# A change to a kernel

A Trainium2 kernel in raw Bass. Each change is traced through the code before it is run; then its result is given, and at the end why.

## The inputs

From the reference program:

~~~python
D_MODEL = 1024
BATCH = 1
SEQ = 2048
DEPTH = 1
N_MIXERS = 2
NORM_EPS = 1e-6
GLA_HEADS = 4
GLA_DK = D_MODEL // 2
GLA_DV = D_MODEL
GLA_DK_HEAD = GLA_DK // GLA_HEADS
GLA_DV_HEAD = GLA_DV // GLA_HEADS
GLA_RANK = 16
GLA_TAU = 16.0
GLA_CHUNK = 64
GLA_IN = 2 * GLA_DK + GLA_DV + GLA_RANK + GLA_DV
DSW_HEADS = 16
DSW_HEAD_DIM = D_MODEL // DSW_HEADS
DSW_WIDTH = DSW_HEADS * DSW_HEAD_DIM
DSW_GROUPS = ((128, 1), (512, 4), (2048, 16))
N_GROUPS = len(DSW_GROUPS)
DSW_IN = N_GROUPS * 3 * DSW_WIDTH + DSW_WIDTH
REL_BUCKETS = 32
REL_MAX_DIST = 2048
CTX_LEN = 256
GRID_W = 64
D_MIX = D_MODEL
D_ATTN = D_MIX // 2
D_CONV = D_MIX - D_ATTN
HEAD_DIM = 64
N_Q_HEADS = D_ATTN // HEAD_DIM
N_KV_HEADS = 2
GROUP = N_Q_HEADS // N_KV_HEADS
ROPE_AXIS_DIM = HEAD_DIM // 2
ROPE_THETA = 10000.0
Q_BLOCK = 128
CONV_WIDTH = 31
CONV_PAD = (CONV_WIDTH - 1) // 2
EPS = 1e-6
Q_LO, Q_HI = 0, D_ATTN
K_LO, K_HI = Q_HI, Q_HI + N_KV_HEADS * HEAD_DIM
D_IN = ZC_HI
def setup_inputs(seed=0):
    out = dict(first_inputs(seed))
    for name, value in second_inputs(seed + 1).items():
        if name != "x":
            out[name + "_2"] = value
    return out
def setup_inputs(seed=0):
    import zlib
    import numpy as np
    out = dict(_drawn_inputs(seed))
    spreads = {}
    factors = {'ctx_2': 8.0,
     'b_mod_2': 4.063,
     'norm_w_2': 3.521,
     'q_norm_w_2': 8.0,
     'k_norm_w_2': 8.0,
     'conv_b_2': 8.0,
     'conv_ln_w_2': 4.416,
     'conv_ln_b_2': 8.0,
     'b_pw_2': 8.0}
    for name, (base, spread) in spreads.items():
        noise = np.random.default_rng([zlib.crc32(name.encode()), seed]).standard_normal(out[name].shape)
        drawn = base * np.exp(spread * noise) if base else spread * noise
        out[name] = __import__('jax').numpy.asarray(drawn.astype(out[name].dtype))
    for name, factor in factors.items():
        out[name] = (out[name] * factor).astype(out[name].dtype)
    return out
~~~

## The kernel

This version passes the check below. Parts that the changes do not touch are left out, as marked.

~~~python
from contextlib import ExitStack
import numpy as np
import concourse.bass as bass
from concourse import mybir
F32 = mybir.dt.float32
F32R = mybir.dt.float32r
U32 = mybir.dt.uint32
ALU = mybir.AluOpType
ACT = mybir.ActivationFunctionType
AX_X = mybir.AxisListType.X
ds = bass.ds
P = 128
SEQ, D = 2048, 1024
KT = D // P
TB = 512
NB = SEQ // TB
NT = TB // P
EPS = 1e-6
UP = 1
GLA_H, GLA_DK, GLA_DV, RANK, CHUNK = 4, 128, 256, 16, 64
# ... lines 21 to 23 left out
COL_Q, COL_K, COL_V, COL_ZA, COL_A, COL_G, COL_ZC = 0, 512, 640, 768, 1280, 1792, 2304
IN2_COLS = ([c for i in range(4) for c in (COL_A + P * i, COL_G + P * i)] + [COL_Q + P * i for i in range(4)] + [COL_K, COL_V]
            + [COL_ZA + P * i for i in range(4)] + [COL_ZC + P * i for i in range(4)])
VROWS = {}
# ... lines 28 to 30 left out
        VROWS[name] = (at, n)
# ... lines 32 to 39 left out
def pools(nc, ctx, phase):
    def sb(name, shape, dt=F32):
        return ctx.enter_context(nc.sbuf_tensor(f"{phase}_{name}", shape, dt))
    def ps(name, shape, dt=F32):
        return ctx.enter_context(nc.psum_tensor(f"{phase}_{name}", shape, dt))
    made = []
    starters = (nc.sync, nc.scalar, nc.vector, nc.gpsimd, nc.tensor)
    def sem(name):
        made.append(nc.alloc_semaphore(f"{phase}_{name}"))
        starters[len(made) % len(starters)].sem_inc(made[-1], UP)
        return made[-1]
    ctx.callback(lambda: clear(nc, made))
    return sb, ps, sem
def modulation(nc, d, keep):
    with ExitStack() as ctx:
        sb, ps, sem = pools(nc, ctx, "mod")
        SLOTS, WC = 4, 512
# ... lines 57 to 63 left out
        bank = [ps(f"bank{i}", [2, WC]) for i in range(2)]
# ... lines 65 to 72 left out
        cols, modv, gains, ident = keep["cols"], keep["modv"], keep["gains"], keep["ident"]
# ... lines 74 to 77 left out
        with nc.Block() as block:
            @block.sync
            def _(sp):
                for n in range(2 * NS):
                    w = d["ada_w"] if n < NS else d["w_mod_2"]
                    if n >= SLOTS:
                        sp.wait_ge(slab_used, UP + n - SLOTS + 1)
                    sp.dma_start(wslab[n % SLOTS][:], w.rearrange("(k p) n -> p k n", p=P)[:, :, WC * (n % NS):WC * (n % NS + 1)]
                                 ).then_inc(slab_landed[n % SLOTS], 16)
            @block.scalar
            def _(act):
                act.dma_start(ident[:], d["ident"]).then_inc(consts_landed, 16)
                act.wait_ge(rows_clear, UP + 1)
                for name, (at, n) in VROWS.items():
                    if name in ("q_norm_w_2", "k_norm_w_2"):
                        for half in range(2):
                            act.dma_start(vrows[at:at + 1, 64 * half:64 * half + 64],
                                          d[name].rearrange("(r c) -> r c", r=1)).then_inc(rows_landed, 16)
                    else:
                        act.dma_start(vrows[at:at + n, :], d[name].rearrange("(r c) -> r c", c=P)).then_inc(rows_landed, 16)
                act.wait_ge(cols_copied, UP + 1)
                act.activation(ctan[:], cols[:, 0:24], ACT.Tanh, scale=0.5).then_inc(tanh_made, 1)
                for n in range(2 * NS):
                    m = n // NS
                    act.wait_ge(slab_used, UP + n + 1)
                    act.activation(rows[m][:, WC * (n % NS):WC * (n % NS + 1)], bank[n % 2][0:1 + m, :], ACT.Copy).then_inc(row_copied, 1)
            @block.tensor
            def _(pe):
                pe.wait_ge(consts_landed, UP + 16)
                pe.wait_ge(rows_landed, UP + 16 * (len(VROWS) + 2))
                pe.transpose(ps_cols[:], vrows[:], ident[:]).then_inc(cols_made, 1)
                pe.wait_ge(silu_made, UP + 1)
                def turn_rows(m, out):
                    pe.wait_ge(row_copied, UP + NS * (m + 1))
                    for j in range(3 * KT):
                        pe.transpose(out[:, j:j + 1] if m == 0 else out[:, j, :], rows[m][:, P * j:P * (j + 1)], ident[0:1 + m, 0:1 + m])
                for n in range(2 * NS):
                    m = n // NS
                    pe.wait_ge(slab_landed[n % SLOTS], UP + 16 * (n // SLOTS) + 16)
                    if n >= 2:
                        pe.wait_ge(row_copied, UP + n - 1)
                    for k in range(KT):
                        lhs = csil[:, k:k + 1] if m == 0 else csil[:].rearrange("p (v k) -> p k v", k=8)[:, k, 1:3]
                        last = pe.matmul(bank[n % 2][0:1 + m, :], lhs, wslab[n % SLOTS][:, k, :], start=(k == 0), stop=(k == KT - 1))
                    last.then_inc(slab_used, 1)
                    if n == NS:
                        turn_rows(0, ps_mod1)
                turn_rows(1, ps_mod2)
                pe.drain().then_inc(mods_made, 1)
            @block.vector
            def _(dve):
                dve.memset(vrows[:], 0.0).then_inc(rows_clear, 1)
                dve.wait_ge(cols_made, UP + 1)
                dve.tensor_copy(cols[:], ps_cols[:]).then_inc(cols_copied, 1)
                dve.wait_ge(tanh_made, UP + 1)
                dve.wait_ge(cols_copied, UP + 1)
                dve.scalar_tensor_tensor(csil[:], ctan[:], 1.0, cols[:, 0:24], ALU.add, ALU.mult).then_inc(mod_step, 1)
                dve.wait_ge(mod_step, UP + 1)
                dve.tensor_scalar(csil[:], csil[:], 0.5, None, ALU.mult).then_inc(silu_made, 1)
                dve.wait_ge(mods_made, UP + 1)
                dve.tensor_tensor(modv[:, 0, :], ps_mod1[:], col("ada_b"), ALU.add).then_inc(mod_step, 1)
                for v in range(2):
                    dve.tensor_tensor(modv[:, 1 + v, :], ps_mod2[:, :, v], col("b_mod_2"), ALU.add).then_inc(mod_step, 1)
                dve.wait_ge(mod_step, UP + 4)
                for v, w in enumerate(("norm_g", "norm_w_2", "norm_w_2")):
                    dve.scalar_tensor_tensor(gains[:, v, :], modv[:, v, 8:16], 1.0, col(w), ALU.add, ALU.mult).then_inc(mod_step, 1)
                dve.tensor_scalar(keep["half_gn"][:], col("gla_norm_g"), 0.5, None, ALU.mult).then_inc(mod_step, 1)
                dve.wait_ge(mod_step, UP + 8)
def newton_rsqrt(dve, y, v, t, step, n):
    dve.tensor_tensor(t, v, y, ALU.mult).then_inc(step, 1)
    dve.wait_ge(step, UP + n + 1)
    dve.scalar_tensor_tensor(t, t, -0.5, y, ALU.mult, ALU.mult).then_inc(step, 1)
    dve.wait_ge(step, UP + n + 2)
    dve.scalar_tensor_tensor(y, t, 1.5, y, ALU.add, ALU.mult).then_inc(step, 2)
# ... lines 152 to 159 left out
def gla_block(nc, d, keep):
# ... lines 161 to 169 left out
    with ExitStack() as ctx:
        sb, ps, sem = pools(nc, ctx, "gla")
        cols, modv, gains, ident = keep["cols"], keep["modv"], keep["gains"], keep["ident"]
# ... lines 173 to 187 left out
        w_hi = [sb(f"w_hi{s}", [P, KT, P], F32R) for s in range(3)]
        w_lo = [sb(f"w_lo{s}", [P, KT, P], F32R) for s in range(3)]
        w2_hi, w2_lo = sb("w2_hi", [P, KT, P], F32R), sb("w2_lo", [P, KT, P], F32R)
# ... lines 191 to 199 left out
        on = sb("on", [P, D])
# ... lines 201 to 217 left out
        x_landed, sq_sum, ms, rs_step, xn = (
            sem(n) for n in ("x_landed", "sq_sum", "ms", "rs_step", "xn"))
        xt, hf, h_hi, h_lo = sem("xt"), sem("hf"), sem("h_hi"), sem("h_lo")
        w_landed = [sem(f"w_landed{s}") for s in range(2)]
        pair_landed = [sem(f"pair_landed{s}") for s in range(3)]
# ... lines 223 to 227 left out
        vt, v_copied = sem("vt"), sem("v_copied")
# ... lines 229 to 234 left out
        xr_landed, xr_t, xr_copied, x1, sq, sq_added, sqs = (
# ... lines 236 to 245 left out
        with nc.Block() as block:
            @block.sync
            def _(sp):
# ... lines 249 to 253 left out
                def load_raw(n):
                    g, col0 = n // 4, P * (n % 4)
# ... lines 256 to 263 left out
                def load_pair(n):
                    j = n % NW
                    sp.wait_ge(proj, UP + n - 2)
                    if n < NW + 3:
                        sp.wait_ge(w_kept[n % 3], UP + 32 * (n // 3))
                    if n < 2 * NW:
                        sp.wait_ge(w_kept[j % 3], UP + 32 * (j // 3 + 1))
                    for part, tile in (("w1_hi", w_hi[n % 3]), ("w1_lo", w_lo[n % 3])):
                        sp.dma_start(tile[:].rearrange("p k n -> p (k n)").bitcast(F32), d[part][j]).then_inc(pair_landed[n % 3], 16)
# ... lines 273 to 281 left out
                    for part, tile in (("w2_hi", w2_hi), ("w2_lo", w2_lo)):
# ... lines 283 to 320 left out
            def _(pool):
# ... lines 322 to 360 left out
            def _(pe):
                def gemm(group, s, banks=G, first_wait=None, between=None):
                    m = group * 4 + s
                    hi, lo = w_hi[m % 3], w_lo[m % 3]
# ... lines 365 to 507 left out
            def _(act):
# ... lines 509 to 521 left out
                def squares_of_x(b, landed):
                    act.wait_ge(x_landed, UP + landed)
                    for t in range(NT):
                        if t:
                            act.wait_ge(sq_sum, UP + b * 4 + t)
                        act.activation(O[:].rearrange("p a b -> p (a b)"), xtok[:, t, :], ACT.Square,
                                       accum_out=xst[:, 0, t:t + 1]).then_inc(sq_sum, 1)
                def shift_x(b, chunks):
                    act.wait_ge(qs_dve, UP + b * 8)
                    act.wait_ge(qs_pool, UP + b * 8)
                    for c in chunks:
                        act.wait_ge(xt, UP + b * 8 + c + 1)
                        act.activation(turned_x(c), XB[c % 2][:], ACT.Identity, bias=modv[:, 0, c:c + 1],
                                       scale=gains[:, 0, c:c + 1]).then_inc(hf, 1)
# ... lines 536 to 563 left out
                for b in range(0, NB):
                    act.wait_ge(glr_done, UP + b + 1)
                    act.activation(glr_t[:], T[0][0:RANK, :], ACT.Copy).then_inc(glr_copied, 1)
                    for j in range(8):
# ... lines 568 to 570 left out
                        act.activation(qk[:, j // 4, j % 4, :], G[j % 2][:], ACT.Copy,
                                       scale=float(GLA_DK) ** -0.5 if j < 4 else 1.0).then_inc(proj_out, 1)
# ... lines 573 to 657 left out
            def _(dve):
# ... lines 659 to 703 left out
                for b in range(0, NB):
# ... lines 705 to 761 left out
                    def rest_of_y(c):
                        dve.wait_ge(y_hi, UP + b * 8 + c + 1)
                        dve.tensor_tensor(a_lo[:, c, :], xr[:, c, :], a_hi[:, c, :].bitcast(F32), ALU.subtract).then_inc(y_lo, 1)
# ... lines 765 to 769 left out
                    def add_squares(c):
                        dve.wait_ge(sq, UP + b * 8 + c + 1)
# ... lines 772 to 775 left out
                        dve.tensor_tensor(eb[:, 3, :], tmp[:, 0, :] if c == 1 else eb[:, 3, :], tmp[:, c % 2, :], ALU.add).then_inc(sq_added, 1)
                    def add_x(c):
                        dve.wait_ge(proj, UP + b * NW + NPROJ + c + 1)
                        dve.wait_ge(xr_copied, UP + b * 8 + c + 1)
                        dve.scalar_tensor_tensor(o_t[:, c, :], G[c % 2][:], modv[:, 0, 16 + c:17 + c], tmp[:, 2 + c % 2, :],
                                                 ALU.mult, ALU.add).then_inc(x1, 1)
# ... lines 782 to 793 left out
                dve.wait_ge(h1, UP + 8 * NB)
HD, NQH, NKV = 64, 8, 2
KEYS, CTX = SEQ + 256, 256
# ... lines 797 to 909 stand in the diff
    NCH = 4
    NTAP = NCH * TAPS
    TAPS_OF_TURN = [8] * 4 + [8] + [7] * 6 + [4, 5, 5, 2, 4, 4, 3, 3, 4, 4, 4]
    CARRIED = sum(TAPS_OF_TURN[:4])
    assert sum(TAPS_OF_TURN) == NTAP and sum(TAPS_OF_TURN[4:8]) <= NTAP // 2
    with ExitStack() as ctx:
        sb, ps, sem = pools(nc, ctx, "proj")
        cols, modv, gains, ident = keep["cols"], keep["modv"], keep["gains"], keep["ident"]
        u_hi = [sb(f"u_hi{i}", [P, KT, TB], F32R) for i in range(2)]
        u_lo = [sb(f"u_lo{i}", [P, KT, TB], F32R) for i in range(2)]
        hbuf = sb("hbuf", [P, KT, TB])
        w_hi = [sb(f"w_hi{s}", [P, KT, P], F32R) for s in range(RING)]
        w_lo = [sb(f"w_lo{s}", [P, KT, P], F32R) for s in range(RING)]
        UB = 2 * LAG
        conv_in = sb("conv_in", [P, NCH, UB + SEQ + PAD])
        CW = TB + LAG
        conv_acc = sb("conv_acc", [P, NCH, CW])
# ... lines 927 to 930 left out
        qraw = sb("qraw", [P, 6, TB])
        conv_rows = qraw[0:TAPS, 4, :]
# ... lines 933 to 936 left out
        G = [ps(f"bank_g{i}", [P, TB]) for i in range(2)]
        BN, BS, BR, BV, BQ = (ps(n, [P, TB]) for n in ("bank_n", "bank_s", "bank_r", "bank_v", "bank_q"))
        consts, cleared, conv_w_turned, conv_w_done = (sem(n) for n in ("consts", "cleared", "conv_w_turned", "conv_w_done"))
        pair_landed = [sem(f"pair_landed{s}") for s in range(RING)]
# ... lines 941 to 947 left out
        vt, v_out, v_stored, z_done = (sem(n) for n in ("vt", "v_out", "v_stored", "z_done"))
        z_stored = [sem(f"z_stored{i}") for i in range(2)]
        zout = sb("zout", [P, 2, TB])
        vraw = qraw[:, 5, :]
        vout = vraw.rearrange("p (t i) -> p t i", t=NT)
        hms, hrs, ht = sb("hms", [P, TB]), sb("hrs", [P, TB]), sb("ht", [P, TB])
        hsquare = (ht, hms)
# ... lines 955 to 960 stand in the diff
        def add_h(eng, b, k):
            eng.wait_ge(hsq, UP + b * KT + k + 1)
            if k > 1:
                eng.wait_ge(hadded, UP + b * (KT - 1) + k - 1)
            eng.tensor_tensor(hrs[:], hsquare[0][:] if k == 1 else hrs[:], hsquare[k % 2][:], ALU.add).then_inc(hadded, 1)
        def window(b):
            return CW if b == NB - 1 else TB
        nc.all_engine_barrier()
# ... lines 969 to 979 stand in the diff
                        sp.dma_start(dst[:], d[src][:, ds(b * TB, TB)]).then_inc(cs_landed, 16)
                    for j in range(NW):
                        if j == 4 and b:
                            sp.wait_ge(taps, UP + b * NTAP)
                            sp.dma_start(conv_y[:, 2:4, ds(b * TB, TB)], conv_acc[:, 2:4, 0:TB]).then_inc(conv_stored[1], 16)
                        if j == 17:
                            sp.wait_ge(taps, UP + b * NTAP + NTAP // 2)
                            sp.dma_start(conv_y[:, 0:2, ds((b + 1) * TB, window(b))], conv_acc[:, 0:2, 0:window(b)]).then_inc(conv_stored[0], 16)
# ... lines 988 to 990 left out
                        if j == 16:
                            sp.wait_ge(v_out, UP + b + 1)
                            sp.dma_start(vtok[:, ds(b * NT + CTX // P, NT), :], vout).then_inc(v_stored, 16)
                        if j >= 14:
# ... lines 995 to 997 left out
                            sp.dma_start(dst, zout[:, i % 2, :]).then_inc(z_stored[i % 2], 16)
                        if j >= 18:
                            for i in ((j - 18,) if j < NW - 1 else (3, 4)):
                                sp.wait_ge(q_done, UP + b * 5 + i + 1)
                                dst = (d["qt"][P * i:P * (i + 1), ds(b * TB, TB)] if i < 4 else
                                       d["kt"][:, ds(b * TB + CTX, TB)])
                                sp.dma_start(dst, qraw[:, i, :]).then_inc(q_stored, 16)
                sp.wait_ge(taps, UP + NB * NTAP)
                sp.dma_start(conv_y[:, 2:4, NB * TB:NB * TB + CW], conv_acc[:, 2:4, :]).then_inc(conv_stored[1], 16)
                for p in range(NCH // 2):
                    sp.wait_ge(conv_stored[p], UP + 16 * NB)
                sp.wait_ge(q_stored, UP + 16 * 5 * NB)
                sp.wait_ge(v_stored, UP + 16 * NB)
# ... lines 1011 to 1016 stand in the diff
                pool.memset(conv_in[:, :, 0:UB], 0.0).then_inc(cleared, 1)
                pool.memset(conv_in[:, :, UB + SEQ:UB + SEQ + PAD], 0.0).then_inc(cleared, 1)
                for b in range(NB):
                    for j in range(NW):
                        if 4 <= j < 4 + KT // 2 and b + 1 < NB:
                            if j == 4:
                                pool.wait_ge(u_done, UP + b * KT + KT)
                            for k in range(max(2 * (j - 4), 1), 2 * (j - 4) + 2):
                                add_h(pool, b + 1, k)
                        if 17 <= j < 22:
                            i = j - 17
                            if i == 0:
                                pool.wait_ge(cs_landed, UP + b * 32 + 32)
                            pool.wait_ge(q_rot, UP + b * 5 + i + 1)
                            pool.tensor_tensor(qraw[:, i, :], qraw[:, i, :], cos[:], ALU.mult).then_inc(q_cos, 1)
                            pool.wait_ge(q_sin, UP + b * 5 + i + 1)
                            pool.wait_ge(q_cos, UP + b * 5 + i + 1)
                            pool.tensor_tensor(qraw[:, i, :], qraw[:, i, :], qsin[:, i % 2, :], ALU.add).then_inc(q_done, 1)
            @block.tensor
            def _(pe):
                pe.wait_ge(consts, UP + 80)
                for c in range(4):
                    last = pe.transpose(BS[:, TAPS * c:TAPS * (c + 1)], conv_rows[:, P * c:P * (c + 1)], ident[0:TAPS, 0:TAPS])
                last.then_inc(conv_w_turned, 1)
                def sum_h(b):
# ... lines 1042 to 1053 stand in the diff
                                pe.wait_ge(u_done, UP + b * 8 + k + 1)
                            for n, (w, a) in enumerate(((hi, u_hi), (hi, u_lo), (lo, u_hi))):
                                last = pe.matmul(G[j % 2][:], w[:, k, :], a[half][:, k, :], start=(k == 0 and n == 0),
                                                 stop=(k == KT - 1 and n == 2))
                        last.then_inc(proj, 1)
                        if 9 <= j < 14:
# ... lines 1060 to 1063 left out
                            pe.matmul(BS[0:NHD, :], head_sum[:, i, :], qsq[:], start=(i == 0), stop=(i == 4)).then_inc(q_sum, 1)
                        if 15 <= j < 20:
# ... lines 1066 to 1068 left out
                            pe.matmul(BQ[:], head_spread[:, i, :], qrs[:], start=True, stop=True).then_inc(q_spread, 1)
                        if 16 <= j < 21:
                            i = j - 16
                            pe.wait_ge(q_n, UP + b * 5 + i + 1)
                            pe.wait_ge(q_sin, UP + b * 5 + i)
                            pe.matmul(BR[:], rot_t[:], qraw[:, i, :], start=True, stop=True).then_inc(q_rot, 1)
# ... lines 1075 to 1085 stand in the diff
                        turn(b, j)
            @block.scalar
            def _(act):
                def square_h(b, k):
                    if k >= 2:
                        act.wait_ge(hadded, UP + b * (KT - 1) + max(k - 2, 1))
                    act.activation(hsquare[k % 2][:], hbuf[:, k, :], ACT.Square).then_inc(hsq, 1)
                def rsqrt_h(b):
                    act.wait_ge(nms, UP + b + 1)
                    act.activation(hrs[:], hms[:], ACT.Ln).then_inc(nln, 1)
                    act.wait_ge(nln, UP + b + 1)
                    act.activation(hrs[:], hrs[:], ACT.Exp, scale=-0.5).then_inc(nrs0, 1)
                def load_pair(n):
# ... lines 1099 to 1109 stand in the diff
                    act.activation(u_hi[b % 2][:, k, :], hbuf[:, k, :], ACT.Identity, bias=modv[:, 1, k:k + 1]).then_inc(u_done_hi, 1)
                act.wait_ge(conv_w_turned, UP + 1)
                act.activation(conv_w[:].rearrange("p c k -> p (c k)"), BS[:, 0:4 * TAPS], ACT.Copy, scale=0.5).then_inc(conv_w_done, 1)
                act.wait_ge(conv_w_done, UP + 1)
                act.activation(spare[:], conv_w[:, 0, 0:1], ACT.Copy).then_inc(evac, 1)
# ... lines 1115 to 1122 stand in the diff
                            act.wait_ge(q_ln, UP + b + 1)
                            act.activation(qrs[:], qrs[:], ACT.Exp, scale=-0.5).then_inc(q_rs0, 1)
                        if 12 <= j < 12 + KT and b + 1 < NB:
# ... lines 1126 to 1133 left out
                        if b * NW + j + RING < NB * NW:
                            load_pair(b * NW + j + RING)
                        if j < 8:
# ... lines 1137 to 1140 left out
                            if j % 2 == 0:
                                act.activation(ga[:, j // 2 % 2, :], G[0][:], ACT.Copy).then_inc(evac, 1)
                            else:
                                act.activation(gt[:, j // 2 % 2, :], G[1][:], ACT.Tanh, scale=0.5).then_inc(evac, 1)
                        elif j < 13:
# ... lines 1146 to 1151 left out
                            act.activation(qsq[:], G[j % 2][:], ACT.Square).then_inc(q_sq, 1)
                            act.activation(qraw[:, i, :], G[j % 2][:], ACT.Copy).then_inc(evac, 1)
                        elif j == 13:
                            act.wait_ge(v_stored, UP + b * 16)
                            act.activation(vraw, G[j % 2][:], ACT.Copy).then_inc(evac, 1)
                        else:
# ... lines 1158 to 1162 left out
                            act.activation(ga[:, i % 2, :], G[j % 2][:], ACT.Copy).then_inc(zraw, 1)
                            act.activation(gt[:, i % 2, :], G[j % 2][:], ACT.Tanh, scale=0.5).then_inc(evac, 1)
                        if j == 9 and b + 1 < NB:
                            rsqrt_h(b + 1)
                        if j == 16:
                            act.wait_ge(vt, UP + b + 1)
                            act.activation(vout, BV[:].rearrange("p (t i) -> p t i", t=NT), ACT.Copy).then_inc(v_out, 1)
            @block.vector
            def _(dve):
                def mean_h(b):
                    dve.wait_ge(nsum, UP + b + 1)
                    dve.tensor_scalar(hms[:], BN[:], 1.0 / D, EPS, ALU.mult, ALU.add).then_inc(nms, 1)
                def rs_h(b):
                    dve.wait_ge(nrs0, UP + b + 1)
                    newton_rsqrt(dve, hrs[:], hms[:], ht[:], nstep, b * 4)
                    dve.wait_ge(nstep, UP + b * 4 + 4)
                def scale_h(b, k):
                    dve.scalar_tensor_tensor(hbuf[:, k, :], hbuf[:, k, :], gains[:, 1, k:k + 1], hrs[:], ALU.mult, ALU.mult).then_inc(hm, 1)
                def rest_u(b, k):
                    dve.wait_ge(u_done_hi, UP + b * 8 + k + 1)
                    dve.scalar_tensor_tensor(u_lo[b % 2][:, k, :], hbuf[:, k, :], modv[:, 1, k:k + 1], u_hi[b % 2][:, k, :].bitcast(F32),
                                             ALU.add, ALU.subtract).then_inc(u_done, 1)
                def tap(b, m):
                    c, k = m // (2 * TAPS) * 2 + m % 2, m % (2 * TAPS) // 2
                    src = conv_in[:, c, ds(b * TB + (UB - LAG - PAD + k), window(b))]
                    acc = conv_acc[:, c, 0:window(b)]
                    if k == 0:
                        dve.tensor_scalar(acc, src, conv_w[:, c, 0:1], None, ALU.mult).then_inc(taps, 1)
                    else:
# ... lines 1192 to 1199 stand in the diff
                    scale_h(0, k)
                    if k:
                        rest_u(0, k - 1)
# ... lines 1203 to 1205 left out
                for b in range(NB):
                    for j in range(NW):
                        if j < 8 and j % 2:
# ... lines 1209 to 1214 stand in the diff
                            dve.wait_ge(q_step, UP + b * 4 + 1)
                            dve.scalar_tensor_tensor(qt[:], qt[:], -0.5, qrs[:], ALU.mult, ALU.mult).then_inc(q_step, 1)
                            dve.wait_ge(q_step, UP + b * 4 + 2)
                            dve.scalar_tensor_tensor(qrs[:], qt[:], 1.5, qrs[:], ALU.add, ALU.mult).then_inc(q_step, 2)
                        if 16 <= j < 21:
                            i = j - 16
                            dve.wait_ge(q_spread, UP + b * 5 + i + 1)
                            at = at_qw if i < 4 else at_kw
                            dve.scalar_tensor_tensor(qraw[:, i, :], qraw[:, i, :], cols[:, at:at + 1], BQ[:], ALU.mult, ALU.mult).then_inc(q_n, 1)
                        if 17 <= j < 22:
# ... lines 1225 to 1232 left out
                            dve.tensor_tensor(qsin[:, i % 2, :], BR[:], sin[:], ALU.mult).then_inc(q_sin, 1)
# ... lines 1234 to 1241 left out
                        if j >= 14:
# ... lines 1243 to 1246 left out
                            dve.scalar_tensor_tensor(zout[:, i % 2, :], gt[:, i % 2, :], 1.0, ga[:, i % 2, :], ALU.add, ALU.mult).then_inc(z_done, 1)
# ... lines 1248 to 1250 left out
                        done = sum(TAPS_OF_TURN[:j])
# ... lines 1252 to 1261 left out
def attention(nc, d, keep):
# ... lines 1263 to 1275 left out
    with ExitStack() as ctx:
        sb, ps, sem = pools(nc, ctx, "att")
        ident = keep["ident"]
# ... lines 1279 to 1297 left out
        (v_landed, ones_landed, k_hi_done, k_lo_done, cleared, ones_row) = (
            sem(n) for n in ("v_landed", "ones_landed", "k_hi_done", "k_lo_done", "cleared", "ones_row"))
# ... lines 1300 to 1327 left out
        with nc.Block() as block:
            @block.sync
            def _(sp):
# ... lines 1331 to 1367 left out
            def _(pool):
                pool.memset(mz[:], 0.0).then_inc(cleared, 1)
                for g in range(NKV):
                    pool.wait_ge(k_hi_done, UP + g + 1)
                    pool.tensor_tensor(k_b[g][0:HD, :], k_raw[g][0:HD, :], k_a[g][0:HD, :].bitcast(F32), ALU.subtract).then_inc(k_lo_done, 1)
                def body(i, s, g, before, after):
                    need(pool, den_sum, i - 1)
                    for j in range(1, POOL_ADDS + 1):
                        pool.wait_ge(p_done, UP + i * NKT + 2 * j + 2)
                        if j > 1:
                            pool.wait_ge(den_pool, UP + i * POOL_ADDS + j - 1)
                        pool.tensor_tensor(den[s][:], pair(0) if j == 1 else den[s][:], pair(j), ALU.add).then_inc(den_pool, 1)
                steps(pool, body)
            @block.tensor
            def _(pe):
# ... lines 1383 to 1456 left out
            def _(act):
# ... lines 1458 to 1502 left out
            def _(dve):
# ... lines 1504 to 1573 left out
def output(nc, d, keep):
    NC = 4
    TILES = NC + KT
    with ExitStack() as ctx:
        sb, ps, sem = pools(nc, ctx, "out")
        cols, modv, ident = keep["cols"], keep["modv"], keep["ident"]
# ... lines 1580 to 1590 left out
        sq = sb("sq", [P, TB])
# ... lines 1592 to 1600 left out
        BM, BV = ps("bank_m", [P, TB]), ps("bank_v", [P, TB])
        w_landed = [sem(f"w_landed{i}") for i in range(4)]
        loads_begun = sem("loads_begun")
        ones_landed, w_hi_done, w_lo_done, lnb_done = (sem(n) for n in ("ones_landed", "w_hi_done", "w_lo_done", "lnb_done"))
# ... lines 1605 to 1611 left out
        stored = [sem(f"stored{i}") for i in range(2)]
# ... lines 1613 to 1618 left out
        with nc.Block() as block:
            @block.sync
            def _(sp):
# ... lines 1622 to 1664 left out
            def _(pool):
                for n in range(2, NWT):
                    pool.wait_ge(w_hi_done, UP + n + 1)
                    pool.tensor_tensor(wo_lo[:, n - 2, :], w_raw[n % 4], wo_hi[:, n - 2, :].bitcast(F32), ALU.subtract).then_inc(w_lo_done, 1)
            @block.tensor
            def _(pe):
# ... lines 1671 to 1714 left out
            def _(act):
# ... lines 1716 to 1746 left out
                def round_w(n):
                    act.wait_ge(w_landed[n % 4], UP + 16 * (n // 4) + 16)
                    if n < 2:
                        act.activation(wp_hi[:, 2 * n:2 * n + 2, :], w_raw[n % 4].rearrange("p (k n) -> p k n", k=2), ACT.Copy,
                                       scale=0.5).then_inc(w_hi_done, 1)
# ... lines 1752 to 1784 left out
            def _(dve):
# ... lines 1786 to 1841 left out
                with dve.Fori(0, NB) as b:
# ... lines 1843 to 1849 left out
                    for j in range(NC):
                        dve.wait_ge(prod, UP + TILES * b + j + 1)
                        dve.scalar_tensor_tensor(z[:, NC + j, :], G[j % 2][:], col("b_pw_2", j), z[:, NC + j, :], ALU.add, ALU.mult).then_inc(gated, 1)
# ... lines 1853 to 1855 left out
                    for c in range(KT):
                        dve.wait_ge(prod, UP + TILES * b + NC + c + 1)
                        dve.scalar_tensor_tensor(h1[:, c, :], G[c % 2][:], half_gate[:, c:c + 1], h1[:, c, :], ALU.mult, ALU.add).then_inc(x_out, 1)
# ... lines 1859 to 1868 left out
                        if c == 6:
                            rest_y(b + 1)
SCRATCH = {"h1t": (D, SEQ), "qt": (512, SEQ), "kt": (P, KEYS), "vtok": (KEYS, P), "za": (512, SEQ), "zc": (512, SEQ),
# ... lines 1872 to 1878 stand in the diff
                "cols": ctx.enter_context(nc.sbuf_tensor("cols", [P, P], F32)),
                "modv": ctx.enter_context(nc.sbuf_tensor("modv", [P, 3, 24], F32)),
                "gains": ctx.enter_context(nc.sbuf_tensor("gains", [P, 3, 8], F32)),
                "half_gn": ctx.enter_context(nc.sbuf_tensor("half_gn", [P, 2], F32))}
        for phase in phases:
            phase(nc, d, keep)
def shape_constants():
# ... lines 1886 to 1896 left out
    place = np.where((i % HD < 32)[:, None], (t // 64)[None, :], (t % 64)[None, :]).astype(np.float32)
    angle = place * freqs[i % 16][:, None].astype(np.float32)
    n = np.arange(5)
    head_of = 2 * n[None, :] + (i // HD)[:, None]
    head_sum = (head_of[:, :, None] == np.arange(10)[None, None, :]).astype(np.float32) / np.float32(HD)
    head_spread = (np.arange(10)[:, None, None] == head_of.T[None, :, :]).astype(np.float32)
    head_ones = (i[:, None] // HD == i[None, :] // HD).astype(np.float32)
    return {"ident": np.eye(P, dtype=np.float32), "sel": sel, "reset": reset, "ones": np.ones((P, P), np.float32),
            "rot_t": rot, "head_ones": head_ones, "head_sum": head_sum, "head_spread": head_spread, "cos": np.cos(angle), "sin": np.sin(angle)}
_INS = ["x", "ctx_2", "c", "c_2", "c_ctx_2", "ada_w", "ada_b", "norm_g", "gla_w_in", "gla_w_alpha", "gla_b_alpha", "gla_norm_g",
        "gla_w_out", "final_g", "w_mod_2", "b_mod_2", "norm_w_2", "w_in_2", "q_norm_w_2", "k_norm_w_2", "conv_w_2", "conv_b_2",
# ... lines 1908 to 1928 left out
~~~

## The check

Each version is built for the chip and then run in the instruction-level simulator with its race detector on. The run must end, and the outputs must be finite and agree with the reference within bounds. A version can fail by a data race, a semaphore race, a deadlock, NaN or inf, wrong values, a read of memory that it has not written, or a refusal by the build. The simulator fills memory that was never written with NaN and refuses most reads of bytes that still belong to an earlier tile.

## Change 1, to the kernel above

~~~diff
--- before.py
+++ after.py
@@ -797,113 +797,6 @@
 TAPS, PAD = 31, 15
 LAG = 16
 CONV_AT = TB + LAG
-def context_keys(nc, d, keep):
-    NC = CTX // P
-    with ExitStack() as ctx:
-        sb, ps, sem = pools(nc, ctx, "ctx")
-        cols, modv, gains, ident = keep["cols"], keep["modv"], keep["gains"], keep["ident"]
-        xc = sb("xc", [P, NC, D])
-        w = sb("w", [P, KT, 2 * P])
-        w_hi, w_lo = sb("w_hi", [P, KT, 2 * P], F32R), sb("w_lo", [P, KT, 2 * P], F32R)
-        u = sb("u", [P, KT, CTX])
-        u_hi, u_lo = sb("u_hi", [P, KT, CTX], F32R), sb("u_lo", [P, KT, CTX], F32R)
-        st = sb("st", [P, 4, NC])
-        junk = sb("junk", [P, NC, D])
-        head_ones = sb("head_ones", [P, P])
-        kraw, ksq, kms, krs, kt = (sb(n, [P, CTX]) for n in ("kraw", "ksq", "kms", "krs", "kt"))
-        vraw, vout = sb("vraw", [P, CTX]), sb("vout", [P, NC, P])
-        XT = [ps(f"bank_xt{i}", [P, 512]) for i in range(2)]
-        BK, BV, BS, BT = (ps(n, [P, 512]) for n in ("bank_k", "bank_v", "bank_s", "bank_t"))
-        landed, w_landed, ones_landed = sem("landed"), sem("w_landed"), sem("ones_landed")
-        sq, ms, ln, rs0, step, xn, xt, um, hi, lo = (sem(n) for n in ("sq", "ms", "ln", "rs0", "step", "xn", "xt", "um", "hi", "lo"))
-        whi, wlo, k_done, v_done, k_read, v_read, ssum, kstep, k_out, vt, v_out, stored = (
-            sem(n) for n in ("whi", "wlo", "k_done", "v_done", "k_read", "v_read", "ssum", "kstep", "k_out", "vt", "v_out", "stored"))
-        at_kw = VROWS["k_norm_w_2"][0]
-        nc.all_engine_barrier()
-        with nc.Block() as block:
-            @block.sync
-            def _(sp):
-                sp.dma_start(xc[:], d["ctx_2"].rearrange("(t p) n -> p t n", p=P)).then_inc(landed, 16)
-                sp.dma_start(w[:], d["w_in_2"].rearrange("(k p) n -> p k n", p=P)[:, :, COL_K:COL_ZA]).then_inc(w_landed, 16)
-                sp.dma_start(head_ones[:], d["head_ones"]).then_inc(ones_landed, 16)
-                sp.wait_ge(k_out, UP + 1)
-                sp.dma_start(d["kt"][:, 0:CTX], kraw[:]).then_inc(stored, 16)
-                sp.wait_ge(v_out, UP + 1)
-                sp.dma_start(d["vtok"].rearrange("(t p) n -> p t n", p=P)[:, 0:NC, :], vout[:]).then_inc(stored, 16)
-                sp.wait_ge(stored, UP + 32)
-            @block.scalar
-            def _(act):
-                act.wait_ge(landed, UP + 16)
-                for t in range(NC):
-                    act.activation(junk[:, t, :], xc[:, t, :], ACT.Square, accum_out=st[:, 0, t:t + 1]).then_inc(sq, 1)
-                act.wait_ge(w_landed, UP + 16)
-                act.activation(w_hi[:], w[:], ACT.Copy).then_inc(whi, 1)
-                act.wait_ge(ms, UP + 1)
-                act.activation(st[:, 2, :], st[:, 1, :], ACT.Ln).then_inc(ln, 1)
-                act.wait_ge(ln, UP + 1)
-                act.activation(st[:, 2, :], st[:, 2, :], ACT.Exp, scale=-0.5).then_inc(rs0, 1)
-                for c in range(KT):
-                    act.wait_ge(xt, UP + c + 1)
-                    act.activation(u[:, c, :], XT[c % 2][:, 0:CTX], ACT.Identity, bias=modv[:, 2, c:c + 1],
-                                   scale=gains[:, 2, c:c + 1]).then_inc(um, 1)
-                act.wait_ge(k_done, UP + 1)
-                act.activation(ksq[:], BK[:, 0:CTX], ACT.Square).then_inc(k_read, 1)
-                act.activation(kraw[:], BK[:, 0:CTX], ACT.Copy).then_inc(k_read, 1)
-                act.wait_ge(v_done, UP + 1)
-                act.activation(vraw[:], BV[:, 0:CTX], ACT.Copy).then_inc(v_read, 1)
-                act.wait_ge(kstep, UP + 1)
-                act.activation(krs[:], kms[:], ACT.Ln).then_inc(ln, 1)
-                act.wait_ge(ln, UP + 2)
-                act.activation(krs[:], krs[:], ACT.Exp, scale=-0.5).then_inc(rs0, 1)
-                act.wait_ge(vt, UP + 1)
-                act.activation(vout[:], BT[:, 0:CTX].rearrange("p (t i) -> p t i", t=NC), ACT.Copy).then_inc(v_out, 1)
-            @block.vector
-            def _(dve):
-                dve.wait_ge(sq, UP + NC)
-                dve.tensor_scalar(st[:, 1, :], st[:, 0, :], 1.0 / D, EPS, ALU.mult, ALU.add).then_inc(ms, 1)
-                dve.wait_ge(whi, UP + 1)
-                dve.tensor_tensor(w_lo[:], w[:], w_hi[:].bitcast(F32), ALU.subtract).then_inc(wlo, 1)
-                dve.wait_ge(rs0, UP + 1)
-                newton_rsqrt(dve, st[:, 2, :], st[:, 1, :], st[:, 3, :], step, 0)
-                dve.wait_ge(step, UP + 4)
-                for t in range(NC):
-                    dve.tensor_scalar(xc[:, t, :], xc[:, t, :], st[:, 2, t:t + 1], None, ALU.mult).then_inc(xn, 1)
-                for c in range(KT):
-                    dve.wait_ge(um, UP + c + 1)
-                    dve.tensor_copy(u_hi[:, c, :], u[:, c, :]).then_inc(hi, 1)
-                    dve.wait_ge(hi, UP + c + 1)
-                    dve.tensor_tensor(u_lo[:, c, :], u[:, c, :], u_hi[:, c, :].bitcast(F32), ALU.subtract).then_inc(lo, 1)
-                dve.wait_ge(ssum, UP + 1)
-                dve.tensor_scalar(kms[:], BS[:, 0:CTX], 1.0 / HD, EPS, ALU.mult, ALU.add).then_inc(kstep, 1)
-                dve.wait_ge(rs0, UP + 2)
-                newton_rsqrt(dve, krs[:], kms[:], kt[:], step, 4)
-                dve.wait_ge(step, UP + 8)
-                dve.wait_ge(k_read, UP + 2)
-                dve.scalar_tensor_tensor(kraw[:], kraw[:], cols[:, at_kw:at_kw + 1], krs[:], ALU.mult, ALU.mult).then_inc(k_out, 1)
-            @block.tensor
-            def _(pe):
-                pe.wait_ge(xn, UP + NC)
-                for c in range(KT):
-                    if c >= 2:
-                        pe.wait_ge(um, UP + c - 1)
-                    for t in range(NC):
-                        last = pe.transpose(XT[c % 2][:, P * t:P * (t + 1)], xc[:, t, P * c:P * (c + 1)], ident[:])
-                    last.then_inc(xt, 1)
-                pe.wait_ge(wlo, UP + 1)
-                for bank, done, col0 in ((BK, k_done, 0), (BV, v_done, P)):
-                    for k in range(KT):
-                        pe.wait_ge(lo, UP + k + 1)
-                        for n, (a, b) in enumerate(((w_hi, u_hi), (w_hi, u_lo), (w_lo, u_hi))):
-                            last = pe.matmul(bank[:, 0:CTX], a[:, k, col0:col0 + P], b[:, k, :], start=(k == 0 and n == 0),
-                                             stop=(k == KT - 1 and n == 2))
-                    last.then_inc(done, 1)
-                pe.wait_ge(ones_landed, UP + 16)
-                pe.wait_ge(k_read, UP + 1)
-                pe.matmul(BS[:, 0:CTX], head_ones[:], ksq[:], start=True, stop=True).then_inc(ssum, 1)
-                pe.wait_ge(v_read, UP + 1)
-                for t in range(NC):
-                    last = pe.transpose(BT[:, P * t:P * (t + 1)], vraw[:, P * t:P * (t + 1)], ident[:])
-                last.then_inc(vt, 1)
 def projections(nc, d, keep):
     NW = 22
     RING = 4
@@ -955,6 +848,23 @@
         spare = sb("spare", [P, 1])
         qsin = sb("qsin", [P, 2, TB])
         zraw = sem("zraw")
+        NC = CTX // P
+        CTX_TILES = (12, 13)
+        x_ctx = conv_acc[:].rearrange("p c n -> p (c n)")[:, 0:NC * D].rearrange("p (t n) -> p t n", t=NC)
+        u_ctx = qsin
+        u_ctx_hi, u_ctx_lo = u_hi[1][:, :, 0:CTX], u_lo[1][:, :, 0:CTX]
+        k_ctx, k_sq = qraw[:, 0, 0:CTX], qraw[:, 0, CTX:2 * CTX]
+        k_ms, k_rs = qraw[:, 1, 0:CTX], qraw[:, 1, CTX:2 * CTX]
+        k_t, v_ctx = qraw[:, 2, 0:CTX], qraw[:, 2, CTX:2 * CTX]
+        v_ctx_out = qraw[:, 3, 0:CTX].rearrange("p (t i) -> p t i", t=NC)
+        head_ones = sb("head_ones", [P, P])
+        x_st = sb("x_st", [P, 4, NC])
+        BK, BX = BR, ps("bank_x", [P, TB])
+        x_landed, x_sq, x_ms, x_ln, x_rs0, x_step, x_n, x_t, x_u, x_hi, x_lo = (
+            sem(n) for n in ("x_landed", "x_sq", "x_ms", "x_ln", "x_rs0", "x_step", "x_n", "x_t", "x_u", "x_hi", "x_lo"))
+        ck_done, cv_done, ck_read, cv_read, ck_sum, ck_ms, ck_ln, ck_rs0, ck_step, ck_out, cv_turned, cv_out, ctx_stored = (
+            sem(n) for n in ("ck_done", "cv_done", "ck_read", "cv_read", "ck_sum", "ck_ms", "ck_ln", "ck_rs0", "ck_step", "ck_out",
+                             "cv_turned", "cv_out", "ctx_stored"))
         h1t = d["h1t"].rearrange("(c p) t -> p c t", p=P)
         conv_y = d["conv_y"].rearrange("(c p) t -> p c t", p=P)
         vtok = d["vtok"].rearrange("(t p) n -> p t n", p=P)
@@ -969,11 +879,17 @@
         with nc.Block() as block:
             @block.sync
             def _(sp):
+                sp.dma_start(x_ctx, d["ctx_2"].rearrange("(t p) n -> p t n", p=P)).then_inc(x_landed, 16)
                 sp.dma_start(hbuf[:], h1t[:, :, 0:TB]).then_inc(h_landed, 16)
+                sp.dma_start(head_ones[:], d["head_ones"]).then_inc(x_landed, 16)
                 for dst, src in ((rot_t, "rot_t"), (head_sum, "head_sum"), (head_spread, "head_spread"), (ones, "ones"), (conv_rows, "conv_w_2")):
                     sp.dma_start(dst[:], d[src]).then_inc(consts, 16)
                 sp.wait_ge(u_done, UP + 8)
                 sp.dma_start(hbuf[:], h1t[:, :, TB:2 * TB]).then_inc(h_landed, 16)
+                sp.wait_ge(cv_out, UP + 1)
+                sp.dma_start(vtok[:, 0:NC, :], v_ctx_out).then_inc(ctx_stored, 16)
+                sp.wait_ge(ck_out, UP + 1)
+                sp.dma_start(d["kt"][:, 0:CTX], k_ctx).then_inc(ctx_stored, 16)
                 for b in range(NB):
                     sp.wait_ge(q_done, UP + b * 5)
                     for dst, src in ((cos, "cos"), (sin, "sin")):
@@ -1011,6 +927,7 @@
                 for i in range(2):
                     sp.wait_ge(z_stored[i], UP + 16 * 4 * NB)
                 sp.wait_ge(h_landed, UP + 16 * NB)
+                sp.wait_ge(ctx_stored, UP + 32)
             @block.gpsimd
             def _(pool):
                 pool.memset(eps[:], EPS).then_inc(cleared, 1)
@@ -1042,12 +959,40 @@
                     pe.wait_ge(nms, UP + b)
                     pe.wait_ge(hadded, UP + (b + 1) * (KT - 1))
                     pe.matmul(BN[:], ones[:], hrs[:], start=True, stop=True).then_inc(nsum, 1)
+                def turn_ctx():
+                    pe.wait_ge(x_n, UP + NC)
+                    for c in range(KT):
+                        if c >= 2:
+                            pe.wait_ge(x_u, UP + c - 1)
+                        bank = (BV, BQ)[c % 2]
+                        for t in range(NC):
+                            last = pe.transpose(bank[:, P * t:P * (t + 1)], x_ctx[:, t, P * c:P * (c + 1)], ident[:])
+                        last.then_inc(x_t, 1)
+                def project_ctx():
+                    for slot, bank, done in ((2, BK, ck_done), (3, BX, cv_done)):
+                        pe.wait_ge(pair_landed[slot], UP + 32)
+                        for k in range(KT):
+                            pe.wait_ge(x_lo, UP + k + 1)
+                            for n, (w, u) in enumerate(((w_hi[slot], u_ctx_hi), (w_hi[slot], u_ctx_lo), (w_lo[slot], u_ctx_hi))):
+                                last = pe.matmul(bank[:, 0:CTX], w[:, k, :], u[:, k, :], start=(k == 0 and n == 0),
+                                                 stop=(k == KT - 1 and n == 2))
+                        last.then_inc(done, 1)
+                def finish_ctx():
+                    pe.wait_ge(x_landed, UP + 32)
+                    pe.wait_ge(ck_read, UP + 1)
+                    pe.matmul(BQ[:, 0:CTX], head_ones[:], k_sq, start=True, stop=True).then_inc(ck_sum, 1)
+                    pe.wait_ge(cv_read, UP + 1)
+                    for t in range(NC):
+                        last = pe.transpose(BV[:, P * t:P * (t + 1)], v_ctx[:, P * t:P * (t + 1)], ident[:])
+                    last.then_inc(cv_turned, 1)
+                turn_ctx()
                 sum_h(0)
+                project_ctx()
                 def turn(b, j):
                         m = b * NW + j
                         hi, lo = w_hi[m % RING], w_lo[m % RING]
                         half = b % 2
-                        pe.wait_ge(pair_landed[m % RING], UP + 32 * (m // RING + 1))
+                        pe.wait_ge(pair_landed[m % RING], UP + 32 * (m // RING + 1 + (m % RING >= 2)))
                         pe.wait_ge(evac, UP + b * NW + j)
                         for k in range(KT):
                             if j == 0:
@@ -1075,11 +1020,14 @@
                         if j == 15:
                             pe.wait_ge(evac, UP + b * NW + 15)
                             pe.wait_ge(v_out, UP + b)
+                            pe.wait_ge(cv_out, UP + 1)
                             for t in range(NT):
                                 last = pe.transpose(BV[:, P * t:P * (t + 1)], vraw[:, P * t:P * (t + 1)], ident[:])
                             last.then_inc(vt, 1)
                         if j == 8 and b + 1 < NB:
                             sum_h(b + 1)
+                        if j == 1 and b == 0:
+                            finish_ctx()
                 pe.wait_ge(conv_w_done, UP + 1)
                 for b in range(NB):
                     for j in range(NW):
@@ -1099,11 +1047,32 @@
                     j = n % NW
                     for part, tile in (("w2_hi", w_hi[n % RING]), ("w2_lo", w_lo[n % RING])):
                         act.dma_start(tile[:].rearrange("p k n -> p (k n)").bitcast(F32), d[part][j]).then_inc(pair_landed[n % RING], 16)
-                for n in range(RING):
+                def load_ctx_pair(slot):
+                    for part, tile in (("w2_hi", w_hi[slot]), ("w2_lo", w_lo[slot])):
+                        act.dma_start(tile[:].rearrange("p k n -> p (k n)").bitcast(F32), d[part][CTX_TILES[slot - 2]]).then_inc(pair_landed[slot], 16)
+                def shift_ctx(c):
+                    act.wait_ge(x_t, UP + c + 1)
+                    if c >= 2:
+                        act.wait_ge(x_lo, UP + c - 1)
+                    act.activation(u_ctx[:, c % 2, 0:CTX], (BV, BQ)[c % 2][:, 0:CTX], ACT.Identity, bias=modv[:, 2, c:c + 1],
+                                   scale=gains[:, 2, c:c + 1]).then_inc(x_u, 1)
+                for slot in range(2, 4):
+                    load_ctx_pair(slot)
+                for n in range(2):
                     load_pair(n)
+                act.wait_ge(x_landed, UP + 16)
+                for i in range(NC):
+                    if i:
+                        act.wait_ge(x_sq, UP + i)
+                    act.activation(zout[:].rearrange("p a b -> p (a b)"), x_ctx[:, i, :], ACT.Square, accum_out=x_st[:, 0, i:i + 1]).then_inc(x_sq, 1)
+                act.wait_ge(x_ms, UP + 1)
+                act.activation(x_st[:, 2, :], x_st[:, 1, :], ACT.Ln).then_inc(x_ln, 1)
+                act.wait_ge(x_ln, UP + 1)
+                act.activation(x_st[:, 2, :], x_st[:, 2, :], ACT.Exp, scale=-0.5).then_inc(x_rs0, 1)
                 act.wait_ge(h_landed, UP + 16)
                 for k in range(KT):
                     square_h(0, k)
+                    shift_ctx(k)
                 rsqrt_h(0)
                 def round_u(b, k):
                     act.wait_ge(hm, UP + b * 8 + k + 1)
@@ -1115,8 +1084,24 @@
                 act.wait_ge(cleared, UP + 3)
                 for k in range(KT):
                     round_u(0, k)
+                act.wait_ge(ck_done, UP + 1)
+                act.activation(k_sq, BK[:, 0:CTX], ACT.Square).then_inc(ck_read, 1)
+                act.activation(k_ctx, BK[:, 0:CTX], ACT.Copy).then_inc(ck_read, 1)
+                act.wait_ge(cv_done, UP + 1)
+                act.activation(v_ctx, BX[:, 0:CTX], ACT.Copy).then_inc(cv_read, 1)
+                for n in range(2, RING):
+                    load_pair(n)
                 for b in range(NB):
                     for j in range(NW):
+                        if b == 0 and j == 3:
+                            act.wait_ge(cv_turned, UP + 1)
+                            act.activation(v_ctx_out, BV[:, 0:CTX].rearrange("p (t i) -> p t i", t=NC), ACT.Copy).then_inc(cv_out, 1)
+                            act.wait_ge(ck_ms, UP + 1)
+                            act.activation(k_rs, k_ms, ACT.Ln).then_inc(ck_ln, 1)
+                            act.wait_ge(ck_ln, UP + 1)
+                            act.activation(k_rs, k_rs, ACT.Exp, scale=-0.5).then_inc(ck_rs0, 1)
+                        if b == 0 and j == 8:
+                            act.wait_ge(ctx_stored, UP + 32)
                         if j == 14:
                             act.wait_ge(q_sum, UP + b * 5 + 5)
                             act.activation(qrs[:], BS[0:NHD, :], ACT.Ln, bias=eps[:]).then_inc(q_ln, 1)
@@ -1192,8 +1177,22 @@
                         dve.wait_ge(taps, UP + b * NTAP + m - 1)
                         dve.scalar_tensor_tensor(acc, src, conv_w[:, c, k:k + 1], acc, ALU.mult, ALU.add).then_inc(taps, 1)
                 at_qw, at_kw = VROWS["q_norm_w_2"][0], VROWS["k_norm_w_2"][0]
-                for k in range(1, KT):
-                    add_h(dve, 0, k)
+                def split_ctx(c):
+                    dve.wait_ge(x_u, UP + c + 1)
+                    dve.tensor_copy(u_ctx_hi[:, c, :], u_ctx[:, c % 2, 0:CTX]).then_inc(x_hi, 1)
+                    dve.wait_ge(x_hi, UP + c + 1)
+                    dve.tensor_tensor(u_ctx_lo[:, c, :], u_ctx[:, c % 2, 0:CTX], u_ctx_hi[:, c, :].bitcast(F32), ALU.subtract).then_inc(x_lo, 1)
+                dve.wait_ge(x_sq, UP + NC)
+                dve.tensor_scalar(x_st[:, 1, :], x_st[:, 0, :], 1.0 / D, EPS, ALU.mult, ALU.add).then_inc(x_ms, 1)
+                dve.wait_ge(x_rs0, UP + 1)
+                newton_rsqrt(dve, x_st[:, 2, :], x_st[:, 1, :], x_st[:, 3, :], x_step, 0)
+                dve.wait_ge(x_step, UP + 4)
+                for i in range(NC):
+                    dve.tensor_scalar(x_ctx[:, i, :], x_ctx[:, i, :], x_st[:, 2, i:i + 1], None, ALU.mult).then_inc(x_n, 1)
+                for k in range(KT):
+                    if k:
+                        add_h(dve, 0, k)
+                    split_ctx(k)
                 mean_h(0)
                 rs_h(0)
                 for k in range(KT):
@@ -1209,6 +1208,15 @@
                             dve.wait_ge(evac, UP + b * NW + j + 2)
                             dst = conv_in[:, j // 2, ds(b * TB + UB, TB)]
                             dve.scalar_tensor_tensor(dst, gt[:, j // 2 % 2, :], 1.0, ga[:, j // 2 % 2, :], ALU.add, ALU.mult).then_inc(glu, 1)
+                        if b == 0 and j == 2:
+                            dve.wait_ge(ck_sum, UP + 1)
+                            dve.tensor_scalar(k_ms, BQ[:, 0:CTX], 1.0 / HD, EPS, ALU.mult, ALU.add).then_inc(ck_ms, 1)
+                        if b == 0 and j == 4:
+                            dve.wait_ge(ck_rs0, UP + 1)
+                            newton_rsqrt(dve, k_rs, k_ms, k_t, ck_step, 0)
+                            dve.wait_ge(ck_step, UP + 4)
+                            dve.wait_ge(ck_read, UP + 2)
+                            dve.scalar_tensor_tensor(k_ctx, k_ctx, cols[:, at_kw:at_kw + 1], k_rs, ALU.mult, ALU.mult).then_inc(ck_out, 1)
                         if j == 14:
                             dve.wait_ge(q_rs0, UP + b + 1)
                             dve.scalar_tensor_tensor(qt[:], BS[0:NHD, :], EPS, qrs[:], ALU.add, ALU.mult).then_inc(q_step, 1)
@@ -1872,7 +1880,7 @@
            "conv_y": (512, CONV_AT + SEQ), "att": (512, SEQ),
            "w1_hi": (32, P, KT * P), "w1_lo": (32, P, KT * P),
            "w2_hi": (22, P, KT * P), "w2_lo": (22, P, KT * P)}
-PHASES = [modulation, gla_block, context_keys, projections, attention, output]
+PHASES = [modulation, gla_block, projections, attention, output]
 def program(nc, d, phases=PHASES):
     with ExitStack() as ctx:
         keep = {"ident": ctx.enter_context(nc.sbuf_tensor("ident_sb", [P, P], F32)),
~~~

### Trace

1. The diff, hunk by hunk.
 - `context_keys` is removed with its pool, its barrier, and its `landed`, `w_landed`, `ones_landed`.
 - Names in `projections`: `x_ctx` over `conv_acc`; `u_ctx` over `qsin`; `u_ctx_hi/lo` over `u_hi[1]`, `u_lo[1]`; `k_*`, `v_ctx*` over `qraw` 0 to 3; new `head_ones`, `x_st`, bank `BX`, `BK = BR`, 24 semaphores.
 - sync: loads of `x_ctx` and `head_ones`, both on `x_landed`; stores on `ctx_stored`; a final wait.
 - tensor: `turn_ctx`, `project_ctx`, `finish_ctx`, a new count on `pair_landed`, a `cv_out` wait at j=15.
 - scalar: slots 2 and 3 first hold tiles 12 and 13; squares, shifts, key evacuation, late `load_pair(2..3)`, waits at j=3 and j=8.
 - vector: `split_ctx`, normalization, key work at j=2 and j=4.
 - `PHASES` drops `context_keys`.

2. Space and shapes. `conv_acc` is 4 × 528 = 2112 words per partition and `x_ctx` takes 2 × 1024 = 2048. `zout` is 2 × 512 = 1024 words, one Square output. `qsin[:, c % 2, 0:256]` fits in 512. SBUF grows by 512 + 32 bytes; the full total needs left-out allocations. PSUM is `G` 2, five named banks and `BX`: 8 of 8 banks from the printed allocations. All fits as printed.

3. Do the weight tiles carry K and V? `IN2_COLS` has 8 entries for A and G, 4 for Q (8 to 11), then `COL_K` at 12 and `COL_V` at 13. Slot 2 gets `CTX_TILES[0]` = 12 and feeds `BK`; slot 3 gets 13 and feeds `BX`. Correct.

4. Can `pair_landed` be met by the wrong load? For slot 2 the two context DMAs give UP+32, and `project_ctx` waits for UP+32. `load_pair(2)` follows `act.wait_ge(ck_done, UP + 1)` and `act.wait_ge(cv_done, UP + 1)`, so no further increment is in flight at that wait, and the matmuls have finished reading. Turn m=2 waits 32 × (0+1+1) = 64; m=6 waits 96; m=86 waits 32 × (21+1+1) = 736. Slots 0 and 1 keep the old count. Each wait is for the full sum of the loads issued so far; the reuse gate in the loop lies in left-out lines, and the diff leaves it alone.

5. First read of `x_ctx`. The writers on this semaphore are
 `sp.dma_start(x_ctx, ...).then_inc(x_landed, 16)` and, after the `hbuf` load, `sp.dma_start(head_ones[:], d["head_ones"]).then_inc(x_landed, 16)`.
 No wait stands between them, so both may be in flight and the semaphore ends at UP+32. The scalar engine does `act.wait_ge(x_landed, UP + 16)` and then squares `x_ctx[:, i, :]`.
 Does UP+16 imply that `x_ctx` landed? The first DMA moves 1 MiB and the second 64 KiB. Suppose 8 engines have posted for `x_ctx` and 8 for `head_ones`: the value is UP+16 and half of `x_ctx` may be absent.
 Could the shared sync queue prevent that? The Trainium skill's DMA page says that completion is not FIFO per issuing engine, that each engine posts its own +1, and that two DMAs in flight sharing a semaphore can satisfy a wait for the first before it has fully landed. It asks for one semaphore per in-flight slot. The strongly ordered write on one SDMA engine protects only that engine's share.
 Is there another guard before the Square? The preceding scalar instructions are weight-load issues; `h_landed` is awaited only afterwards. No guard exists. The wait can be met by different increments.
 The tensor engine's `pe.wait_ge(x_landed, UP + 32)` is for the full sum and is sound; only the scalar wait for UP+16 is partial.

6. Comparison with the other shared semaphores, to test whether that is too strict. `consts` has five DMAs and is awaited at 80. `cs_landed` has two per block and is awaited at b·32+32. `h_landed` is awaited at 16 while its second DMA is issued only after `u_done` reaches UP+8. `ctx_stored` is awaited at 32. Each printed one awaits a full sum or gates the next DMA. The removed phase kept `landed` and `ones_landed` apart, so the merged wait is a new kind of access here.

7. Scalar and vector startup. The scalar order is square 0, shift 0, square 1, shift 1, square 2. The vector order is split 0, add 1, split 1, add 2. Square 2 waits `hadded` 1, which needs `hsq` 2 and split 0: available. Square 4 waits `hadded` 2, from add 2, which needs `hsq` 3: available. Square 7 waits `hadded` 5, which needs `hsq` 6. Shift 2 waits `x_lo` 1; shift 7 waits `x_lo` 6 and `x_t` 8. PE column 7 waits `x_u` 6. No cycle.

8. Reuse of `conv_acc`. Could a tap overwrite `x_ctx` while PE still transposes it? Split 7 waits `x_u` 8, and shift 7 waits `x_t` 8, which the last transpose increments. Vector taps come after split 7, so that is closed.

9. Key path. `ck_done` leads to two scalar reads of `BK`, `ck_read` 1 and 2; `v_ctx` is filled before `cv_read`. After turn 1 PE writes `BQ` and `BV`. Their context readers finished, because `project_ctx` waited `x_lo` 8, which follows `x_u` 8. Vector at j=2 writes `k_ms`; scalar at j=3 waits `ck_ms` and makes `k_rs`; vector at j=4 waits `ck_rs0` and `ck_read` 2 and writes `k_ctx`. Vector at j=3 needs the scalar's evacuation of turn 3, which needs only `ck_ms` from j=2. No deadlock.

10. Are `qraw` 0 to 3 released before block 0 fills them at j=8? `act.wait_ge(ctx_stored, UP + 32)` covers both stores. Sync issues them after `u_done` 8, `cv_out` and `ck_out`, none of which needs turn 8. `conv_rows` is `qraw` 4, so there is no overlap.

11. Banks later. `BV` at j=15 waits `cv_out`. `BR` at j=16 waits `q_n`, a vector result after j=4's `ck_read` 2. `BQ` at j=15 follows vector work of j=14, past the j=2 read of `BQ`. `u_hi[1]` is rewritten by scalar after its `ck_done` and `cv_done` waits, and the rewrite of `u_lo[1]` waits on that. All closed.

12. Weighing. Arithmetic, tile reuse, slot counts and progress close on printed lines. The fault is step 5: a wait for 16 on a semaphore that two concurrent DMAs raise by 16 each. The ambiguity is fixed in program structure on every schedule, while stale bytes in the Square would appear only on some. The forecast is a semaphore race at the scalar wait on `x_landed`; the unordered read of `x_ctx` is its consequence.

Verdict before the run: it fails with a semaphore race (chance of passing: 17 in 100).

### Result

The version failed with a semaphore race.

~~~text
SemaphoreRace: Activation (I-12363) waits for semaphore $145 proj_x_landed >= 17, which can be met by SP (I-9387) (incremented it to 17) and also by SP (I-9389) (incremented it to 33): on hardware the wait may pass after either.
~~~

## Trying a fix

Step 5 found this fault: SP I-9387 raises `proj_x_landed` to 17 and I-9389 to 33, the `x_ctx` and `head_ones` loads, while Activation I-12363 waits for 17, which is UP+16. The scalar wait must count both loads, UP+32, as the tensor wait already does.

~~~diff
--- before.py
+++ after.py
@@ -1061,5 +1061,5 @@
                 for n in range(2):
                     load_pair(n)
-                act.wait_ge(x_landed, UP + 16)
+                act.wait_ge(x_landed, UP + 32)
                 for i in range(NC):
                     if i:
~~~

Only two DMAs increment `x_landed`, so UP+32 needs both in full, and the Square then reads a landed `x_ctx`. Both are issued before any wait of the printed sync stream in this block, so no cycle arises. No semaphore or space is added. The other new waits count full sums or gate the next increment; the left-out lines around the reused tiles remain the main risk of a hidden second fault. Chance of passing: 85 in 100.

The patched version passed the check.

The run confirms that a wait for both loads removes the race; the patched version was not run on a chip. It cures the fault with more order than needed: the squares of `x_ctx` now wait for `head_ones` too, and that overlap is given up. A separate semaphore for `head_ones` would keep it. The forecast's "count full sums or gate the next increment" is false: `pe.wait_ge(ck_read, UP + 1)` does neither, and is safe because the scalar engine's second increment follows its first.

## Why change 1 failed

The deciding rule is on the Trainium skill's DMA page: the SDMA engines of a DMA finish independently, so partial increments of two DMAs in flight can fill a wait meant for the first. Before the change, `context_keys` kept `landed` and `ones_landed` apart, so its wait for `landed` counted one DMA only. On a chip the Square could read stale `x_ctx` and spoil the context statistics; this was not run.

The trace in hindsight. Step 5 decided it, with the right pair of DMAs and the right wait. Step 9 is false where it says turn 3's evacuation "needs only `ck_ms` from j=2": at j=3 the scalar engine also waits `cv_turned` and `ck_ln` before evacuating. Its finding of no deadlock stands, since `finish_ctx` raises `cv_turned` before turn 2, and the scalar engine's own Ln raises `ck_ln`. Step 11's order for `BQ` at j=15 and step 4's later slot reuse lean on left-out lines, so step 12 is false where it says that tile reuse and slot counts "close on printed lines". The patched version keeps those accesses unchanged and passed, which settles them for this check only.

To carry over. When separate loads are merged into one phase, check for each DMA semaphore whether a wait for less than the full sum can run while another DMA on it is in flight; give each such load its own semaphore, wait for the full sum of the loads that may be in flight, or issue the later DMA only after the wait for the earlier one has passed.
